# A change to a kernel

A Trainium2 kernel in raw Bass. Each change is traced through the code before it is run; then its result is given, and at the end why.

## The inputs

From the reference program:

~~~python
D_MODEL = 1024
BATCH = 1
SEQ = 256
DEPTH = 1
EPS = 1e-6
CONV_WIDTH = 4
MIX_WIDTH = 2 * D_MODEL
ATT_HEAD_DIM = 64
ATT_WIDTH = MIX_WIDTH // 4
ATT_HEADS = ATT_WIDTH // ATT_HEAD_DIM
Q_BLOCK = 128
SSD_HEAD_DIM = 64
SSD_WIDTH = MIX_WIDTH // 2
SSD_HEADS = SSD_WIDTH // SSD_HEAD_DIM
SSD_GROUPS = 2
SSD_STATE = 128
SSD_CHUNK = 128
SSD_CONV_DIM = SSD_WIDTH + 2 * SSD_GROUPS * SSD_STATE
DT_MIN = 0.001
DT_MAX = 0.1
LRU_WIDTH = MIX_WIDTH // 4
LRU_BLOCKS = 8
LRU_BLOCK_DIM = LRU_WIDTH // LRU_BLOCKS
LRU_C = 8.0
IN_SIZES = (ATT_WIDTH, ATT_WIDTH, ATT_WIDTH, ATT_WIDTH, ATT_HEADS,
            SSD_WIDTH, SSD_CONV_DIM, SSD_HEADS,
            LRU_WIDTH, LRU_WIDTH)
D_IN = sum(IN_SIZES)
DEPTH_2 = 2
MIX_WIDTH_2 = D_MODEL // 2
RET_HEAD_DIM = 128
RET_HEADS = MIX_WIDTH_2 // RET_HEAD_DIM
RET_CHUNK = 128
ROPE_BASE = 10000.0
RWKV_HEAD_DIM = 64
RWKV_HEADS = MIX_WIDTH_2 // RWKV_HEAD_DIM
DECAY_LORA = 64
AAA_LORA = 64
GATE_LORA = 128
CONV_WIDTH_2 = 3
N_GROUPS = 4
def setup_inputs(seed=0):
    out = dict(first_inputs(seed))
    for name, value in second_inputs(seed + 1).items():
        if name != "x":
            out[name + "_2"] = value
    return out
def setup_inputs(seed=0):
    import zlib
    import numpy as np
    out = dict(_drawn_inputs(seed))
    spreads = {}
    factors = {'q_norm_g': 7.177,
     'k_norm_g': 8.0,
     'ssd_conv_b': 2.712,
     'lru_b_a': 8.0,
     'lru_b_x': 8.0,
     'norm1_g_2': 4.027,
     'norm2_g_2': 4.43,
     'final_norm_g_2': 25.321,
     'b_ada_2': 3.425,
     'b_gate_2': 8.0,
     'ret_gn_g_2': 31.384,
     'rwkv_w_lora_2': 2.986,
     'rwkv_k_k_2': 200.0,
     'rwkv_k_a_2': 5.444,
     'rwkv_gn_g_2': 200.0,
     'b_router_group_2': 31.305,
     'b_router_expert_2': 21.041,
     'rwkv_w0_2': 3.062}
    for name, (base, spread) in spreads.items():
        noise = np.random.default_rng([zlib.crc32(name.encode()), seed]).standard_normal(out[name].shape)
        drawn = base * np.exp(spread * noise) if base else spread * noise
        out[name] = jnp.asarray(drawn.astype(out[name].dtype))
    for name, factor in factors.items():
        out[name] = (out[name] * factor).astype(out[name].dtype)
    return out
~~~

## The kernel

This version passes the check below. Parts that the changes do not touch are left out, as marked.

~~~python
import math
from collections import namedtuple
from contextlib import ExitStack
import numpy as np
import concourse.bass as bass
from concourse import mybir
F32 = mybir.dt.float32
I32 = mybir.dt.int32
ALU = mybir.AluOpType
ACT = mybir.ActivationFunctionType
AX = mybir.AxisListType
P = 128
S = 256
NT = S // P
D = 1024
ND = D // P
EPS = 1e-6
LAYERS = 2
A_H, A_D = 8, 64
# ... lines 20 to 52 left out
SLOTS = 3
SLAB = 4096
CAP = 32
QUAD = P // CAP
N_QUAD = N_E // QUAD
GROUP = QUAD * SLAB
# ... lines 59 to 98 left out
    at, out = 0, {}
# ... lines 100 to 103 left out
def chain(eng, sem, past=0):
# ... lines 105 to 112 left out
        self.nc, self.ctx, self.io = nc, ctx, io
# ... lines 114 to 118 left out
        at, n = self.columns[name]
# ... lines 120 to 126 left out
        for sem in reversed(sems):
# ... lines 128 to 139 left out
N_ADA = LAYERS * 6 * D // ADA_COLS
ROW_F, ROWS = 32, P
# ... lines 142 to 144 left out
    at = [COL_XBC + X_W, COL_XBC, COL_XBC + 512, COL_ZX, COL_ZX + 512, COL_Q, COL_Q + A_W, COL_XL,
          COL_Q + 2 * A_W, COL_Q + 3 * A_W, COL_ZL]
    return [w_in[:, :, a:a + 512] for a in at] + [w_out[:, 4 * r:4 * r + 4, :] for r in OUT_ROWS]
OUT_ROWS = (1, 2, 0, 3)
FIRST_TILES = [(-1, 0, ROW_F + A_H, None)]
# ... lines 150 to 174 left out
class First:
    def __init__(self, k, sem):
        self.k, self.nc, self.sem = k, k.nc, sem
        self.made = self.taken = self.rows = 0
    def slab(self, s, cols):
        n = SLAB // cols
        return self.k.ring[:, s % SLOTS, :].rearrange("p (k c) -> p k c", k=n)
    def wait_slab(self, pe, s):
        pe.wait_ge(self.sem.ring_loaded[s % SLOTS], 16 * (s // SLOTS + 1))
    def fill(self, pe, tiles):
        k, nc, sem = self.k, self.nc, self.sem
        while self.made < tiles * ND:
            t, j = self.made // ND, self.made % ND
            s, c, w, half = FIRST_TILES[t]
# ... lines 189 to 198 left out
            if half is None:
                ins = nc.tensor.matmul(k.ps[0:w, t % 2, 0:S], slab[:, j, c:c + w], k.u_in[:, j, :], start=j == 0, stop=j == ND - 1)
            else:
                ins = nc.tensor.matmul(k.ps[:, t % 2, 0:w], k.u_in[:, j, half * P:(half + 1) * P], slab[:, j, c:c + w],
# ... lines 203 to 207 left out
    def modulate(self, pe, steps):
        k, nc, sem = self.k, self.nc, self.sem
        for kind, g in steps:
            if kind == "turn":
                pe.wait_ge(sem.ada_stored, g + 1)
                rows = k.const("ident").rearrange("p (i c) -> p i c", c=32)[:, :, 0]
                for c in range(2):
                    ins = nc.tensor.matmul(k.ps[:, 7, 4 * c:4 * c + 4], k.ada_rows[:, c * P:(c + 1) * P], rows, start=True, stop=True)
                ins.then_inc(sem.mods_turned, 1)
                continue
# ... lines 218 to 225 left out
        k, nc, sem = self.k, self.nc, self.sem
# ... lines 227 to 234 left out
    def scale(self, dve, rows):
        k, nc, sem = self.k, self.nc, self.sem
        while self.rows < rows:
            n = self.rows
# ... lines 239 to 252 left out
            self.rows += 1
    def store(self, act, tiles):
        k, nc, sem = self.k, self.nc, self.sem
# ... lines 256 to 282 left out
def first_loads(k, f, block):
    nc, io, sem = k.nc, k.io, f.sem
    slabs = first_slabs(k)
    @block.sync
    def _(sp):
        def slab(s):
            if SLOTS <= s < RING_SLABS + SLOTS:
                sp.wait_ge(sem.tile_done, FIRST_LAST[s - SLOTS] + 1)
            elif s >= SLOTS:
                sp.wait_ge(sem.out_used, s - SLOTS - RING_SLABS + 1)
            n, c = slabs[s].shape[1:]
            sp.dma_start(k.ring[:, s % SLOTS, :].rearrange("p (k c) -> p k c", k=n), slabs[s]).then_inc(sem.ring_loaded[s % SLOTS], 16)
# ... lines 295 to 318 left out
def first_params(k, f, block):
    nc, io, sem = k.nc, k.io, f.sem
    tile_rows = lambda ap: ap.rearrange("(r c) -> r c", c=P)
    row = lambda name: tile_rows(io[name][0])
    taps = lambda name: io[name][0].rearrange("i (r c) -> (i r) c", c=P)
    parts = [("ssd_w", TAPS * N_C, taps("ssd_conv_w")), ("ssd_b", N_C, row("ssd_conv_b")), ("ssd_g", N_X, row("ssd_norm_g")),
             ("lru_w", TAPS * N_L, taps("lru_conv_w")), ("lru_b", N_L, row("lru_conv_b")), ("lru_b_a", N_L, row("lru_b_a")),
             ("lru_b_x", N_L, row("lru_b_x")), ("lru_lambda", N_L, row("lru_lambda")),
             ("q_norm", 1, io["q_norm_g"]), ("k_norm", 1, io["k_norm_g"])]
    at, cols, loads = ND, {"norm": k.cols[:, 0:ND]}, []
    for name, r, src in parts:
        cols[name] = k.cols[:, at:at + r]
        for c in range(0, P, src.shape[1]):
            loads.append((k.rows[at:at + r, c:c + src.shape[1]], src))
# ... lines 333 to 345 left out
    def _(pool):
# ... lines 347 to 355 left out
        pieces = [ada[l, g, j] for l in range(LAYERS) for g in range(N_ADA // LAYERS) for j in range(ND // ADA_ROWS)]
# ... lines 357 to 365 left out
    for l in range(LAYERS):
# ... lines 367 to 371 left out
def first_norm(k, f, block):
    nc, io, sem = k.nc, k.io, f.sem
    gain = k.cols[:, 0:ND]
    @block.scalar
    def _(act):
        act.dma_start(k.c_raw[:, :], io["c_2"][0].rearrange("(p j) -> p j", j=ND)).then_inc(sem.c_loaded, 16)
        act.dma_start(k.rows[0:ND, :], io["norm_g"][0].rearrange("(r c) -> r c", c=P)).then_inc(sem.norm_loaded, 16)
# ... lines 379 to 386 left out
        for t in range(NT):
            act.wait_ge(sem.x_loaded, 16 * NT)
            ins = nc.scalar.activation(k.x_junk[:, t, :], k.x_tok[:, t, :], ACT.Square, accum_out=k.x_rstd[:, t:t + 1])
# ... lines 390 to 399 left out
    def _(pe):
        pe.wait_ge(sem.ident_loaded, 16)
        pe.wait_ge(sem.norm_loaded, 16)
        nc.tensor.transpose(k.ps[:, 7, 0:ND], k.rows[0:ND, :], k.const("ident")[0:ND, 0:ND]).then_inc(sem.gain_turned, 1)
# ... lines 404 to 422 left out
def rotation_tables(k, f, dve):
    nc, sem = k.nc, f.sem
# ... lines 425 to 434 left out
    for dst, quarter in ((k.sin, 0.0), (k.cos, 0.25)):
# ... lines 436 to 438 left out
        for part in parts:
            step(nc.vector.scalar_tensor_tensor(dst[:, :], turns[:, :], -part, src[:, :], ALU.mult, ALU.add))
# ... lines 441 to 446 left out
def ssd_inputs(k, f, block):
    nc, sem, cols = k.nc, f.sem, f.cols
# ... lines 449 to 451 left out
    def _(pe):
# ... lines 453 to 456 left out
        nc.tensor.transpose(k.ps[:, 2, 0:n], k.rows[0:n, :], k.const("ident")[0:n, 0:n]).then_inc(sem.rows_turned, 1)
# ... lines 458 to 524 left out
    def _(dve):
        step = chain(dve, sem.sp_chain)
        n = f.n_rows
        rows = slice(0, ROW_F + A_H)
        y, e, w, w2 = (k.soft[rows, i, :] for i in range(4))
        sp = k.sp_rows[rows, :]
        dve.wait_ge(sem.small_loaded, 64)
        dve.wait_ge(sem.stored, 1)
        step(nc.vector.tensor_scalar(y, k.dtf[rows, :], k.row_p[rows, 0:1], k.row_p[rows, 1:2], ALU.add, ALU.mult))
# ... lines 534 to 541 left out
        step(nc.vector.tensor_scalar(e, sp, k.row_p[rows, 2:3], None, ALU.mult))
# ... lines 543 to 590 left out
def ssd_scan(k, f, block):
    nc, sem, cols = k.nc, f.sem, f.cols
# ... lines 593 to 640 left out
    def _(act):
# ... lines 642 to 663 left out
        for g in range(X_G):
            act.wait_ge(sem.gated, g + 1)
            nc.scalar.activation(square[:, g, :, :], z[:, 4 * g:4 * g + 4, :], ACT.Square).then_inc(sem.squared, 1)
# ... lines 667 to 715 left out
def attention(k, f, block):
    nc, sem, cols = k.nc, f.sem, f.cols
# ... lines 718 to 782 left out
    def _(act):
        f.store(act, T_XL)
        act.wait_ge(sem.stored, T_XL)
        for n, src in enumerate((kk, q)):
            nc.scalar.activation(k.qk_square[:, n, :], flat(src), ACT.Square).then_inc(sem.qk_squared, 1)
# ... lines 788 to 843 left out
    nc, sem, cols = k.nc, f.sem, f.cols
# ... lines 845 to 858 left out
    nc, sem = k.nc, f.sem
# ... lines 860 to 862 left out
        ins = nc.tensor.transpose(k.ps[:, 1, g * P:g * P + n], k.layer_rows[0:n, g, :], k.const("ident")[0:n, 0:n])
    ins.then_inc(sem.layer_rows_turned, 1)
def modulation(k, f, dve):
    nc, sem = k.nc, f.sem
# ... lines 867 to 869 left out
        ins = nc.vector.tensor_copy(k.layer_cols[:, g * P:g * P + n], k.ps[:, 1, g * P:g * P + n])
# ... lines 871 to 880 left out
def lru_and_out(k, f, block):
    nc, io, sem, cols = k.nc, k.io, f.sem, f.cols
# ... lines 883 to 887 left out
    def _(pe):
# ... lines 889 to 891 left out
        for n in range(2 * N_L):
# ... lines 893 to 897 left out
            if n == 5:
                pe.wait_ge(sem.out_copied, N_A)
                for j in range(ND):
                    for half in range(NT):
                        nc.tensor.matmul(k.ps[:, 3 + j // 2, j % 2 * S + half * P:j % 2 * S + (half + 1) * P],
                                         k.x_tok[:, half, j * P:(j + 1) * P], k.const("ident"),
                                         start=j % 2 == 0 and half == 0, stop=False, skip_group_check=True)
        ready = {0: (sem.ssd_ready, 1), 2: (sem.att_ready, 1), 3: (sem.lru_ready, 1)}
        for n, row in enumerate(OUT_ROWS):
# ... lines 907 to 910 left out
            for j in range(ND):
                for m in range(4):
                    ins = nc.tensor.matmul(k.ps[:, 3 + j // 2, j % 2 * S:(j % 2 + 1) * S], slab[:, m, j * P:(j + 1) * P],
                                           mix[:, 4 * row + m, :], start=False, stop=n == 3 and m == 3, skip_group_check=True)
# ... lines 915 to 949 left out
        sp, e, w1, w2, rate = (k.lru_small[:, i, :] for i in range(5))
# ... lines 951 to 981 left out
def first_memory(k):
    base = (k.nc.sbuf_base + 31) // 32 * 32
    end = [0]
    def at(name, kb, shape, dt=F32):
        end[0] = max(end[0], kb + math.prod(shape) / 256)
        return k.nc.alloc_sbuf_tensor_at(name, [P, *shape], dt, offset=base + int(kb * 1024))
# ... lines 988 to 993 left out
    k.ada_rows, k.rows, k.cols = at("ada_rows", 57.5, [256]), at("rows", 58.5, [P]), at("cols", 59, [P])
# ... lines 995 to 1001 left out
    k.layer_rows, k.pos = at("layer_rows", 67.75, [LAYERS * 2, P]), at("positions", 117.25, [S], I32)
# ... lines 1003 to 1021 left out
def first_block(k):
    nc = k.nc
    first_memory(k)
    one = [nc.alloc_semaphore(name=n) for n in FIRST_SIGNALS]
    ring = [nc.alloc_semaphore(name=f"ring{i}_loaded") for i in range(SLOTS)]
    ada = [nc.alloc_semaphore(name=f"ada{i}_loaded") for i in range(ADA_SLOTS)]
# ... lines 1028 to 1038 left out
STEPS = QUAD * SLAB // 8
def expert_rows(io, l, g, part, first=0, count=4):
    rows = io[("w_exp_gate_2", "w_exp_up_2", "w_exp_down_2")[g % 3]][l, part, g // 3, :, first:first + count, :, :]
    return rows.rearrange("p j e c -> p (j e c)")
def group_slot(k, g):
    return k.slots[:, (g + 1) % 2, :]
N_IN = 11
N_MIX = N_IN + 9 + 2
# ... lines 1047 to 1062 left out
IN_TILES = [(0, 0, P, None), (0, P, P, None)]
# ... lines 1064 to 1083 left out
def turn(nc, k, out, src, half, by="ident_64"):
    return nc.tensor.matmul(out, src, k.const(by)[half, :], start=True, stop=True)
class Layer:
    def __init__(self, k, l, sems):
        self.k, self.l, self.nc = k, l, k.nc
        self.sem = sems
        self.past = Past(*(n * l for n in SIGNALS.values()))
        self.made = self.taken = 0
    def slab(self, i, cols):
        n = SLAB // cols if cols > 2 * P else ND
        return self.k.ring[:, (self.l * N_MIX + i) % SLOTS, 0:n * cols].rearrange("p (k c) -> p k c", k=n)
    def wait_slab(self, pe, i):
        n = self.l * N_MIX + i
        pe.wait_ge(self.k.mix_loaded[n % SLOTS], 16 * (n // SLOTS + 1))
# ... lines 1098 to 1102 left out
    def products(self, pe, upto):
        k, nc = self.k, self.nc
        while self.made < upto:
            t, j = self.made // ND, self.made % ND
            s, c, w, half = IN_TILES[t]
# ... lines 1108 to 1116 left out
            if half is None:
                ins = nc.tensor.matmul(k.ps[:, IN_BANK[t], 0:S], slab[:, j, c:c + w], k.h[:, j, :],
                                       start=j == 0, stop=j == ND - 1)
            else:
                ins = nc.tensor.matmul(k.ps[:, IN_BANK[t], 0:w], k.h[:, j, half * P:(half + 1) * P], slab[:, j, c:c + w],
# ... lines 1122 to 1143 left out
def layer_params(k):
    io = k.io
    tile_rows = lambda ap: ap.rearrange("(r c) -> r c", c=P)
    where, loads, used = [], [], []
    for l in range(LAYERS):
        row = lambda name: tile_rows(io[name][l])
        parts = [("b_ada", 6 * ND, row("b_ada_2")), ("b_gate", 3 * ND, row("b_gate_2")),
                 ("norm1", ND, row("norm1_g_2")), ("norm2", ND, row("norm2_g_2")), ("mu", N_K, row("rwkv_mu_2")),
                 ("ret_g", N_M, row("ret_gn_g_2")), ("w0", N_M, row("rwkv_w0_2")), ("a0", N_M, row("rwkv_a0_2")),
                 ("k_k", N_M, row("rwkv_k_k_2")), ("k_a", N_M, row("rwkv_k_a_2")),
                 ("r_k", N_M, io["rwkv_r_k_2"][l].rearrange("(j h) c -> j (h c)", h=2)),
                 ("rwkv_g", N_M, row("rwkv_gn_g_2")),
                 ("conv_w", 3 * N_M, io["conv_w_2"][l].rearrange("i (r c) -> (i r) c", c=P)),
                 ("final", ND, tile_rows(io["final_norm_g_2"]))]
        at, place = 2 * P * l, {}
# ... lines 1159 to 1168 left out
def layer_loads(k, y, block):
    l, sem, past, io = y.l, y.sem, y.past, k.io
    slabs = mix_slabs_2(k, l)
    @block.sync
    def _(sp):
        def load(i):
            n = l * N_MIX + i
            kk, c = slabs[i].shape[1:]
            dst = k.ring[:, n % SLOTS, 0:kk * c].rearrange("p (k c) -> p k c", k=kk)
            sp.dma_start(dst, slabs[i]).then_inc(k.mix_loaded[n % SLOTS], 16)
# ... lines 1179 to 1184 left out
                    sp.wait_ge(sem.gate_done, past.gate_done + n * ND + 4 * (s + 1))
                else:
                    sp.wait_ge(sem.product_done, past.product_done + (n + 1) * ND)
            else:
                sp.wait_ge(sem.w_o_done, past.w_o_done + 4 * (i - N_IN - 9 + 1))
        def load_half(g, part):
            slot = group_slot(k, g)[:, part * GROUP // 2:(part + 1) * GROUP // 2]
            sp.dma_start(slot, expert_rows(io, l, g, part)).then_inc(sem.half_loaded[(g + 1) % 2][part][l], 16)
        def load_steps(g, part, first, count, loaded, back=0):
            at = part * GROUP // 2 + (first - back) * STEPS
            sp.dma_start(group_slot(k, g)[:, at:at + count * STEPS], expert_rows(io, l, g, part, first, count)
# ... lines 1196 to 1201 stand in the diff
            load(i)
        for dst, src in ((k.wa_lora[0:64, :], io["rwkv_w_lora_2"][l]), (k.wa_lora[64:P, :], io["rwkv_a_lora_2"][l]),
                         (k.g_lora[:, :], io["rwkv_g_lora_2"][l])):
            sp.dma_start(dst, src).then_inc(sem.lora_loaded, 16)
        for i in range(SLOTS, N_MIX - 2):
            left(i - SLOTS)
            load(i)
        sp.wait_ge(sem.y_done, past.y_done + NC)
        sp.wait_ge(sem.ret_ready, past.ret_ready + 1)
        sp.wait_ge(sem.conv_ready, past.conv_ready + 1)
# ... lines 1212 to 1235 stand in the diff
                    load_steps(g, part, 3, 1, sem.last_steps_loaded[2][l])
                else:
                    load_half(g, part)
def norm_in(k, y, block):
    nc, sem, past = k.nc, y.sem, y.past
    mod = k.mod[:, y.l, :]
    @block.scalar
    def _(act):
        if y.l == 0:
            nc.scalar.preload_act_table_set("natural_log_exp_and_others")
        squares(k, y, act)
# ... lines 1247 to 1270 left out
def router_weights(k, y, dve):
    sem = y.sem
    by_row = lambda a, n: a.rearrange("p (j o) -> p j o", o=1).broadcast_to([P, a.shape[1], n])
    mod_8 = k.const("mod_8").rearrange("p (o c) -> p o c", o=1).broadcast_to([P, 2 * ND, ND])
    for l in range(LAYERS):
        mod = k.mod[:, l, 3 * ND:5 * ND]
        dve.tensor_tensor(k.spread_mod[:, l, :, :], mod_8, by_row(mod, ND), ALU.mult)
        ins = dve.tensor_tensor(k.w_shift[:, l, :, :], k.w_router[:, l, :, :], by_row(mod[:, 0:ND], N_G + N_E), ALU.mult)
    ins.then_inc(sem.shift_ready, 1)
    dve.wait_ge(sem.shift_ready, 1)
    for l in range(LAYERS):
        gain = k.mod[:, l, 4 * ND:5 * ND]
        dve.tensor_tensor(k.w_router[:, l, :, :], k.w_router[:, l, :, :], by_row(gain, N_G + N_E), ALU.mult)
def router_products(k, y, pe):
    sem = y.sem
    pe.wait_ge(sem.shift_ready, 1)
    sums = k.ps[:, 7, 0:LAYERS * (N_G + N_E)]
    rows = k.ps[:, 7, 128:128 + LAYERS * 2 * ND]
# ... lines 1289 to 1291 left out
    at = k.columns["by_8"][0] + P - P // ND
    for j in range(ND):
        ins = pe.matmul(rows, k.consts[:, at - P // ND * j:at - P // ND * j + P], spread[:, :, j, :], start=False,
                        stop=j == ND - 1, skip_group_check=True)
    ins.then_inc(sem.shift_done, 1)
def router_constants(k, y, dve):
    sem = y.sem
    dve.wait_ge(sem.shift_done, 1)
    dve.tensor_tensor(k.b_router[:, :, :], k.b_router[:, :, :],
                      k.ps[:, 7, 0:LAYERS * (N_G + N_E)].rearrange("p (l c) -> p l c", l=LAYERS), ALU.add)
    dve.tensor_copy(k.row_mod[:, :, :, :].rearrange("p l n j -> p (l n j)"), k.ps[:, 7, 128:128 + LAYERS * 2 * ND]
# ... lines 1303 to 1306 left out
def squares(k, y, act):
    sem, past = y.sem, y.past
    for i in range(ND // 2):
# ... lines 1310 to 1312 left out
        act.activation(k.h[:, js, :], k.x[:, js, :], ACT.Square).then_inc(sem.squared, 1)
def mean_of_squares(k, y, pe):
    sem, past = y.sem, y.past
# ... lines 1316 to 1318 left out
        ins = pe.matmul(k.ps[:, 2, 0:S], k.const("mean_d"), k.h[:, j, :], start=j == 0, stop=j == ND - 1)
    ins.then_inc(sem.mean_done, 1)
def rwkv_inputs(k, y, block):
    nc, sem, past, cols = k.nc, y.sem, y.past, k.cols_2[y.l]
# ... lines 1323 to 1369 left out
    def _(act):
# ... lines 1371 to 1391 left out
        nc.scalar.activation(e[:, :, :], kh[:, :, :], ACT.Square).then_inc(sem.kk_sq, 1)
# ... lines 1393 to 1431 left out
        at = chunks(cs[:, :, :])
# ... lines 1433 to 1478 left out
    nc, sem, past = k.nc, y.sem, y.past
# ... lines 1480 to 1687 left out
def rwkv_norm(k, y, block):
    nc, sem, past, cols = k.nc, y.sem, y.past, k.cols_2[y.l]
# ... lines 1690 to 1704 left out
    def _(act):
        act.wait_ge(sem.y_stored, past.y_stored + NC)
        nc.scalar.activation(sq, y2, ACT.Square).then_inc(sem.rw_squared, 1)
# ... lines 1708 to 1725 left out
def retention(k, y, block):
    nc, sem, past, cols = k.nc, y.sem, y.past, k.cols_2[y.l]
    rot, tmp, sc, p = k.rot, k.rot_tmp, k.ret_scores, k.p_ret
    rows, sq, rstd = tmp[:, 0:4, :], tmp[:, 4:8, :], rot[:, 0:4, :]
# ... lines 1730 to 1760 left out
    def _(act):
# ... lines 1762 to 1764 left out
        nc.scalar.activation(banks(sq), k.ps[:, 2:4, :], ACT.Square).then_inc(sem.ret_squared, 1)
# ... lines 1766 to 1776 left out
    def _(dve):
# ... lines 1778 to 1792 left out
        at = k.columns["decay_0"][0]
# ... lines 1794 to 1798 left out
        nc.vector.tensor_tensor(banks(rows), k.ps[:, 2:4, :], banks(rstd), ALU.mult).then_inc(sem.ret_scaled, 1)
# ... lines 1800 to 1821 left out
def merge(k, y, block):
    nc, sem, past, cols = k.nc, y.sem, y.past, k.cols_2[y.l]
# ... lines 1824 to 1827 left out
    def _(pe):
        for n in range(3):
# ... lines 1830 to 1847 left out
            for j in range(ND):
                t = n * ND + j
                if t >= 4:
                    pe.wait_ge(sem.product_used, past.product_used + t - 3)
# ... lines 1852 to 1867 left out
        for j in range(ND):
# ... lines 1869 to 1873 left out
            for i in range(ND):
                pe.wait_ge(sem.product_used, past.product_used + 2 * ND + i + 1)
# ... lines 1876 to 1882 left out
    def _(act):
        for n in range(3):
            for j in range(ND):
                t, b = n * ND + j, BRANCHES[n] * ND + j
                act.wait_ge(sem.gate_done, past.gate_done + t + 1)
                if n:
                    act.wait_ge(sem.product_used, past.product_used + t - ND + 1)
                else:
                    act.wait_ge(sem.rwkv_ready, past.rwkv_ready + 1)
                nc.scalar.activation(gates[:, j, :], k.ps[:, t % 4, 0:S], ACT.Sigmoid,
                                     bias=cols["b_gate"][:, b:b + 1]).then_inc(sem.gate_stored, 1)
        nc.scalar.preload_act_table_set("natural_log_exp_and_others")
# ... lines 1895 to 1901 stand in the diff
        nc.scalar.activation(k.token_rstd[:, :], k.token_rstd[:, :], ACT.Ln, bias=k.eps[:, 0:1], scale=1.0 / D
                             ).then_inc(sem.ln_done, 1)
        act.wait_ge(sem.ln_done, past.ln_done + 2)
        nc.scalar.activation(k.token_rstd[:, :], k.token_rstd[:, :], ACT.Exp, scale=-0.5).then_inc(sem.rstd_done, 1)
    @block.vector
    def _(dve):
        for n in range(3):
            for j in range(ND):
                t = n * ND + j
                dve.wait_ge(sem.gate_stored, past.gate_stored + t + 1)
                dve.wait_ge(sem.product_done, past.product_done + t + 1)
                ps = k.ps[:, 4 + t % 4, 0:S]
                if n == 0:
                    nc.vector.tensor_tensor(merged[:, j, :], ps, gates[:, j, :], ALU.mult).then_inc(sem.product_used, 1)
                else:
                    nc.vector.tensor_tensor(gates[:, j, :], ps, gates[:, j, :], ALU.mult).then_inc(sem.merge_chain, 1)
                    dve.wait_ge(sem.merge_chain, past.merge_chain + t - ND + 1)
                    dve.wait_ge(sem.product_used, past.product_used + t - ND + 1)
                    nc.vector.tensor_tensor(merged[:, j, :], merged[:, j, :], gates[:, j, :], ALU.add
                                            ).then_inc(sem.product_used, 1)
# ... lines 1922 to 1931 left out
def rest_loads(k, y, sp):
    io, l, rest = k.io, y.l, y.sem.rest[y.l]
    wide = k.rest_wide
    with overflow(k, y, sp):
# ... lines 1936 to 1940 left out
        with sp.Fori(0, N_QUAD) as q:
            for i in range(QUAD):
                sp.wait_ge(rest.products, q * (2 * QUAD) + (2 * i + 2))
                for part in range(2):
                    half = [k.ring[:, n, part * SLAB // 2:(part + 1) * SLAB // 2].rearrange("p (j c) -> p j c", j=4)
                            for n in range(3)]
                    sp.dma_start(half[0], io["w_exp_gate_2"][l, part, q, :, :, i, :]).then_inc(rest.gate_loaded, 16)
                    sp.dma_start(half[1], io["w_exp_up_2"][l, part, q, :, :, i, :]).then_inc(rest.up_loaded, 16)
                    sp.dma_start(half[2], io["w_exp_down_2"][l, part, q, :, :, i, :]).then_inc(rest.down_loaded, 16)
        sp.wait_ge(rest.products, 2 * N_E + 2)
def rest_products(k, y, pe):
    nc, sem, past, rest = k.nc, y.sem, y.past, y.sem.rest[y.l]
# ... lines 1953 to 1986 left out
    nc, rest = k.nc, y.sem.rest[y.l]
# ... lines 1988 to 1994 left out
    nc, rest = k.nc, y.sem.rest[y.l]
# ... lines 1996 to 2019 left out
    nc, sem, past = k.nc, y.sem, y.past
# ... lines 2021 to 2028 left out
    nc, sem, past = k.nc, y.sem, y.past
# ... lines 2030 to 2032 left out
    top, index, mask, rank, weight, rest = k.top, k.index, k.mask, k.rank, k.weight, k.rest
# ... lines 2034 to 2103 left out
        ins = dve.tensor_tensor(k.pick[:, q % 2, t, :, :], slot, number, ALU.is_equal)
    ins.then_inc(y.sem.picked, 1)
def router_rest(k, y, dve):
    nc, sem, past = k.nc, y.sem, y.past
# ... lines 2108 to 2126 left out
def experts(k, y, block):
    nc, sem, past, l = k.nc, y.sem, y.past, y.l
    rows, act_buf, gu, gu_t, y_rows = k.gathered, k.silu_rows, k.gu, k.gu_t, k.y_rows
# ... lines 2130 to 2133 left out
    @block.tensor
    def _(pe):
        def gather(q):
            pe.wait_ge(sem.picked, past.picked + q + 1)
            for b, left in enumerate((sem.rows_left, sem.rows_right)):
                if q >= 1:
                    pe.wait_ge(left, (past.rows_left, past.rows_right)[b] + q)
                for j in range(4 * b, 4 * b + 4):
                    for t in range(NT):
                        ins = nc.tensor.matmul(k.ps[:, 2 + b, j % 4 * P:(j % 4 + 1) * P], h2_tok[:, t, j, :],
                                               picks[:, q % 2, t, :], start=t == 0, stop=t == NT - 1)
# ... lines 2145 to 2152 stand in the diff
                r = slice(i * CAP, (i + 1) * CAP)
                ins = nc.tensor.matmul(k.ps[r, bank, :], left[:, at + j, r], rows[:, i, :], start=at + j == 0,
                                       stop=last and j == 3)
            return ins
        def four(bank, left, half, at, last):
            for j in range(4):
                ins = step_of_four(bank, left, half, at, j, last)
            return ins
        def turn_weights(q):
            pe.wait_ge(sem.weighted, past.weighted + q + 1)
            pe.wait_ge(sem.rows_left, past.rows_left + min(q + 2, N_QUAD))
# ... lines 2164 to 2166 left out
        def scatter_rows(q, tiles):
            for j in tiles:
                if j % 4 == 0:
                    pe.wait_ge(sem.y_rows_stored, past.y_rows_stored + 2 * q + j // 4 + 1)
# ... lines 2171 to 2176 left out
        pe.wait_ge(sem.tokens_copied, past.tokens_copied + 1)
        gather(0)
        for q in range(N_QUAD):
            if q == N_QUAD - 1:
                rest_products(k, y, pe)
            if q:
                pe.wait_ge(sem.y_rows_stored, past.y_rows_stored + 2 * q)
            halves = [[group_slot(k, 3 * q + n)[:, i * GROUP // 2:(i + 1) * GROUP // 2] for i in range(2)] for n in range(3)]
            for half, ready in enumerate((sem.rows_left, sem.rows_right)):
                loaded(3 * q, half)
                pe.wait_ge(ready, (past.rows_left, past.rows_right)[half] + q + 1)
# ... lines 2188 to 2195 stand in the diff
            for half in range(2):
                loaded(3 * q + 1, half)
                four(1, rows[:, q % 2, :, :], halves[1][half], 4 * half, half == 1).then_inc(sem.halves_used, 1)
            if q + 1 < N_QUAD:
                if q:
                    pe.wait_ge(sem.scatter_ready, past.scatter_ready + q)
                gather(q + 1)
            pe.wait_ge(sem.gu_done, past.gu_done + q + 1)
            for f in range(N_F):
                ins = nc.tensor.transpose(k.ps[:, 0, f * P:(f + 1) * P], gu_cols[:, f, :], k.const("ident"))
            ins.then_inc(sem.gu_turned, 1)
# ... lines 2207 to 2224 stand in the diff
                pe.wait_ge(sem.last_steps_loaded[0][l], 16)
                for j in range(4):
                    if j >= 2:
                        pe.wait_ge(sem.last_steps_loaded[j - 1][l], 16)
                    ins = step_of_four(0, gu_t, halves[2][1], 0, j, True)
                    if j == 0:
                        pe.wait_ge(sem.scatter_ready, past.scatter_ready + q + 1)
                        scatter_rows(q, range(4))
                ins.then_inc(sem.halves_used, 1)
                scatter_rows(q, range(4, ND))
    @block.scalar
    def _(act):
        def take_rows(q):
            act.wait_ge(sem.gathered, past.gathered + 2 * q + 2)
            for j in range(4, ND):
                ins = nc.scalar.activation(rows[:, q % 2, j, :], k.ps[:, 3, j % 4 * P:(j % 4 + 1) * P], ACT.Identity,
# ... lines 2241 to 2248 left out
        for q in range(N_QUAD):
            if q == N_QUAD - 1:
                rest_activations(k, y, act)
            act.wait_ge(sem.halves_used, past.halves_used + 6 * q + 2)
            if q:
                act.wait_ge(sem.gu_done, past.gu_done + q)
            nc.scalar.activation(act_buf[:, :], k.ps[:, 0, :], ACT.Silu).then_inc(sem.act_done, 1)
# ... lines 2256 to 2259 left out
            act.wait_ge(sem.halves_used, past.halves_used + 6 * q + 5)
            if q:
                act.wait_ge(sem.scattered, past.scattered + q)
            nc.scalar.activation(out[:, 0:512], k.ps[:, 1, :], ACT.Copy).then_inc(sem.y_rows_stored, 1)
            act.wait_ge(sem.halves_used, past.halves_used + 6 * q + 6)
            nc.scalar.activation(out[:, 512:D], k.ps[:, 0, :], ACT.Copy).then_inc(sem.y_rows_stored, 1)
    @block.vector
    def _(dve):
        def take_rows(q):
            dve.wait_ge(sem.gathered, past.gathered + 2 * q + 1)
            for j in range(4):
                ins = nc.vector.tensor_scalar(rows[:, q % 2, j, :], k.ps[:, 2, j * P:(j + 1) * P], gain[:, j:j + 1],
# ... lines 2272 to 2282 left out
        for q in range(N_QUAD):
            if q == N_QUAD - 1:
                rest_sums(k, y, dve)
            dve.wait_ge(sem.act_done, past.act_done + q + 1)
            dve.wait_ge(sem.halves_used, past.halves_used + 6 * q + 4)
            if q:
                dve.wait_ge(sem.gu_turned, past.gu_turned + q)
            nc.vector.tensor_tensor(gu[:, :], act_buf[:, :], k.ps[:, 1, :], ALU.mult).then_inc(sem.gu_done, 1)
            if q + 1 < N_QUAD:
                take_rows(q + 1)
            dve.wait_ge(sem.gathered, past.gathered + 2 * q + 2)
            weigh(q)
            dve.wait_ge(sem.gu_turned, past.gu_turned + q + 1)
            if q:
                dve.wait_ge(sem.halves_used, past.halves_used + 6 * q)
            nc.vector.tensor_copy(gu_t[:, :, :].rearrange("p f c -> p (f c)"), k.ps[:, 0, :]).then_inc(sem.gu_t_ready, 1)
# ... lines 2299 to 2304 left out
def memory_map(k):
    base = (k.nc.sbuf_base + 31) // 32 * 32
    def at(name, kb, shape, dt=F32):
        return k.nc.alloc_sbuf_tensor_at(name, [P, *shape], dt, offset=base + int(kb * 1024))
# ... lines 2309 to 2318 left out
    k.gram = at("gram", 48, [NC, 2, N_M, 2, CHUNK])
    k.m, k.inv = at("m_target", 64, [NC, N_M, CHUNK]), at("inverse", 68, [NC, 2, N_M, CHUNK])
    k.z, k.block_m = at("z_inv", 76, [NC, N_M, CHUNK]), at("level_blocks", 80, [2, NC, N_M, CHUNK])
    k.x_rhs, k.u = at("x_rhs", 88, [N_M, CHUNK]), at("u_neg", 89, [NC, N_M, CHUNK])
    k.s0, k.kb_tok = at("states", 93, [NC, N_M, CHUNK]), at("kb_tok", 97, [2, NC - 1, N_M, CHUNK])
    k.p_ret = at("p_ret", 103, [4 * N_M, S])
    k.v_ret = k.p_ret[:, 8:12, :].rearrange("p (t j) s -> p t (j s)", t=NT)
    k.rot, k.rot_tmp = at("rotated", 28, [8, S]), at("rot_tmp", 36, [8, S])
    k.v_mean = at("v_mean", 50.5, [NT * R_H, 1])
    k.ret_scores = at("ret_scores", 44, [R_H, 3 * P])
    k.p_conv, k.conv_in = at("p_conv", 58, [3 * N_M, S]), at("conv_in", 70, [N_M, S + 2])
    k.gates, k.merged = at("gates", 20, [ND, S]), at("merged", 28, [ND, S])
# ... lines 2331 to 2336 stand in the diff
    k.y_rows = at("y_rows", 28, [ND, P])
    k.y_tok = at("y_tok", 8, [NT, D])
    small = 0
    k.logits = at("logits", small, [NT, N_G + N_E])
    k.rest = at("rest", small + 0.5, [NT, P])
    for n, name in enumerate(("hit", "mask", "rank", "weight")):
        k.router_small.append(at(name, small + 1.5 + n / 4, [NT, N_E]))
    k.hit, k.mask, k.rank, k.weight = k.router_small
    k.chosen = [at(f"chosen{i}", small + 2.5 + i / 4, [NT, N_E]) for i in range(2)]
    k.top = [at(f"top{i}", small + 3 + i / 32, [NT, 1]) for i in range(3)]
# ... lines 2347 to 2353 stand in the diff
    k.rest_gate, k.rest_gu = at("gate_act", 93, [2, 2, S]), at("gate_up", 97, [2, 2, S])
    assert base + RING_AT + 4 * SLOTS * SLAB <= k.nc.sbuf_usable_end, (base, k.nc.sbuf_usable_end)
SIGNALS = dict(
    squared=4, mean_done=1, ln_done=2, rstd_done=2, scaled=8, h_ready=8, lora_loaded=48, tile_done=40, shifted=14,
    stored=26, kept=14, squashed=2, wa_done=1, g_done=1, kk_sq=1, w_sig=1, a_sig=1, kk_sum=1, kk_done=1,
    kk_clamped=1, kk_ln=1, kk_rstd=1, bonus_in=1, bonus_sum=1, bonus_ready=1, v_turned=1, v_ready=1, g_stored=1,
    used=3, exps=3, ends_ready=1, keys_ready=1, vec_chain=6, m_done=1, m_stored=1, inv_in=1, inv_ready=4, inv_t_in=4,
    inv_t_ready=4, block_ready=5, gram_done=4, gram_masked=4, kb_turned=1, kb_stored=1, z_done=10, z_stored=10,
    upd_done=10, level_done=10, x_done=4, x_stored=4, u_done=4, u_stored=4, s_done=3, s_stored=3, y_done=4,
    y_stored=4, rw_squared=1, rw_var=1, rw_ln=1, rw_rstd=1, rw_chain=2, rwkv_ready=1,
    rotated=1, scores_done=1, decayed=1, out_done=1, ret_centred=1,
# ... lines 2365 to 2375 stand in the diff
    k.sin, k.cos = k.sb("sin", [P, S]), k.sb("cos", [P, S])
    k.mod = k.sb("mod", [P, LAYERS, 6 * ND])
    k.keep = k.sb("one_less_mu", [P, LAYERS, N_K])
    k.layer_cols = k.sb("layer_cols", [P, LAYERS * 2 * P])
    k.wa_lora, k.g_lora = k.sb("wa_lora", [P, MW]), k.sb("g_lora", [P, MW])
    k.w_router = k.sb("w_router", [P, LAYERS, ND, N_G + N_E])
    k.b_router = k.sb("b_router", [P, LAYERS, N_G + N_E])
    k.row_mod = k.sb("row_mod", [P, LAYERS, 2, ND])
    k.rest_t = k.sb("rest_t", [P, S])
    k.overflow = k.sb("overflow", [1, 1], I32)
    k.router_small = []
def second_block(k):
    nc, io = k.nc, k.io
    memory_map(k)
    k.mix_loaded = [nc.alloc_semaphore(name=f"mix_slot{i}_loaded") for i in range(SLOTS)]
    sems = Signals(*(nc.alloc_semaphore(name=n) for n in SIGNALS),
                   [[[nc.alloc_semaphore(name=f"expert_slot{i}_half{b}_loaded_layer{l}") for l in range(LAYERS)]
# ... lines 2393 to 2399 stand in the diff
        for l in range(LAYERS):
            y = Layer(k, l, sems)
            layer_loads(k, y, block)
            norm_in(k, y, block)
            rwkv_inputs(k, y, block)
            rwkv_chunks(k, y, block)
            rwkv_norm(k, y, block)
            retention(k, y, block)
            merge(k, y, block)
            router(k, y, block)
            experts(k, y, block)
            add_experts(k, y, block)
        finish(k, Layer(k, LAYERS, sems), block)
def finish(k, y, block):
    nc, io, sem, past = k.nc, k.io, y.sem, y.past
# ... lines 2415 to 2417 left out
    def _(act):
        squares(k, y, act)
# ... lines 2420 to 2453 left out
def program(nc, io):
    with ExitStack() as ctx:
# ... lines 2456 to 2461 left out
        k.mods = k.sb("mods", [P, LAYERS * 6 * ND])
        k.rstd = k.sb("rstd", [P, S])
        k.ps = ctx.enter_context(nc.psum_tensor("ps", [P, 8, 512], F32))
        kept(k)
        k.ring = nc.alloc_sbuf_tensor_at("ring", [P, SLOTS, SLAB], F32, offset=(nc.sbuf_base + 31) // 32 * 32 + RING_AT)
# ... lines 2467 to 2476 left out
def kernel(**inputs):
# ... lines 2478 to 2483 left out
    a = arrays["w_ada_2"].reshape(LAYERS, P, ND // ADA_ROWS, ADA_ROWS, N_ADA // LAYERS, ADA_COLS)
    arrays["w_ada_2"] = np.ascontiguousarray(a.transpose(0, 4, 2, 1, 3, 5)).reshape(
        LAYERS, N_ADA // LAYERS, ND // ADA_ROWS, P, ADA_ROWS * ADA_COLS)
    for name in ("w_exp_gate_2", "w_exp_up_2"):
        a = arrays[name].reshape(LAYERS, N_QUAD, QUAD, P, 2, 4, FF)
        arrays[name] = np.ascontiguousarray(a.transpose(0, 4, 1, 3, 5, 2, 6))
    a = arrays["w_exp_down_2"].reshape(LAYERS, N_QUAD, QUAD, P, N_F, 2, D // 2)
    arrays["w_exp_down_2"] = np.ascontiguousarray(a.transpose(0, 5, 1, 3, 4, 2, 6))
    io = {name: nc.dram_tensor(f"in_{name}", a.shape, mybir.dt.from_np(a.dtype), kind="ExternalInput").ap()
          for name, a in arrays.items()}
    io["out"] = nc.dram_tensor("out", (1, S, D), F32, kind="ExternalOutput").ap()
    io["expert_weights"] = nc.dram_tensor("expert_weights", (N_E, S), F32, kind="Internal").ap()
# ... lines 2496 to 2498 left out
~~~

## The check

Each version is built for the chip and then run in the instruction-level simulator with its race detector on. The run must end, and the outputs must be finite and agree with the reference within bounds. A version can fail by a data race, a semaphore race, a deadlock, NaN or inf, wrong values, a read of memory that it has not written, or a refusal by the build. The simulator fills memory that was never written with NaN and refuses most reads of bytes that still belong to an earlier tile.

## Change 1, to the kernel above

~~~diff
--- before.py
+++ after.py
@@ -1196,6 +1196,8 @@
                          ).then_inc(loaded, 16)
         def load_gates(i):
             load_steps(0, i // 2, i % 2 * 2, 2, sem.half_loaded[1][i // 2][l])
+        def load_early(row):
+            sp.dma_start(k.early_rows[:, row - 2, :], expert_rows(io, l, 0, 0, row, 1)).then_inc(sem.early_loaded, 16)
         for i in range(SLOTS):
             if l:
                 sp.wait_ge(sem.halves_used, past.halves_used - 2)
@@ -1212,24 +1214,41 @@
         load_gates(0)
         for part in range(2):
             load_half(1, part)
-        sp.dma_start(k.spare_slot[:, :], expert_rows(io, l, 2, 0, 0, 1)).then_inc(sem.spare_loaded[l], 16)
+        sp.dma_start(k.spare_slot[:, :], expert_rows(io, l, 2, 0, 0, 1)).then_inc(sem.spare_loaded, 16)
         for i in range(N_MIX - 2, N_MIX):
             left(i - SLOTS)
             load(i)
         for i in range(SLOTS):
             left(N_MIX - SLOTS + i)
-            load_gates(1 + (N_MIX * (l + 1) + i) % SLOTS)
+            free = (N_MIX * (l + 1) + i) % SLOTS
+            if free:
+                load_gates(1 + free)
+            else:
+                load_steps(2, 0, 1, 2, sem.spare_loaded, -1)
+            if i == 0:
+                sp.wait_ge(sem.product_used, past.product_used + 3 * ND)
+                load_early(2)
+        load_early(3)
         for g in range(2, N_GROUPS):
             if g == N_GROUPS - 3:
                 rest_loads(k, y, sp)
             for part in range(2):
                 if g == 2 and part == 0:
                     sp.wait_ge(sem.first_steps_used, past.first_steps_used + 1)
-                    load_steps(g, part, 1, 1, sem.half_loaded[1][0][l], 1)
-                    sp.wait_ge(sem.halves_used, past.halves_used + 1)
-                    load_steps(g, part, 2, 2, sem.half_loaded[1][0][l], 1)
+                    load_steps(g, 0, 3, 1, sem.half_loaded[1][0][l], 3)
+                    sp.wait_ge(sem.first_steps_used, past.first_steps_used + 2)
+                    sp.dma_start(group_slot(k, g)[:, STEPS:2 * STEPS], expert_rows(io, l, g, 1, 0, 1)
+                                 ).then_inc(sem.half_loaded[1][0][l], 16)
+                    continue
+                if g == 2:
+                    sp.wait_ge(sem.first_steps_used, past.first_steps_used + 3)
+                    load_steps(g, 1, 1, 2, sem.half_loaded[1][1][l], 1)
+                    sp.wait_ge(sem.halves_used, past.halves_used + 2)
+                    load_steps(g, 1, 3, 1, sem.half_loaded[1][1][l], 1)
                     continue
                 sp.wait_ge(sem.halves_used, past.halves_used + 2 * (g - 2) + part + 1)
+                if g == 4 and part == 0:
+                    sp.wait_ge(sem.first_steps_used, past.first_steps_used + 4)
                 if g == N_GROUPS - 1 and part == 1:
                     load_steps(g, part, 0, 2, sem.last_steps_loaded[0][l])
                     load_steps(g, part, 2, 1, sem.last_steps_loaded[1][l])
@@ -1895,7 +1914,7 @@
         for b in range(2):
             act.wait_ge(sem.x_turned, past.x_turned + b + 1)
             for t in range(NT):
-                ins = nc.scalar.activation(k.squares[:, b, t, :], k.ps[:, 4 + 2 * t + b, :], ACT.Square,
+                ins = nc.scalar.activation(k.squares[b][:, t, :], k.ps[:, 4 + 2 * t + b, :], ACT.Square,
                                            accum_out=k.square_sums[:, b, t:t + 1])
         ins.then_inc(sem.token_sums, 1)
         act.wait_ge(sem.token_sum, past.token_sum + 1)
@@ -2145,8 +2164,8 @@
                 ins.then_inc(sem.gathered, 1)
         def loaded(g, part):
             s = (g + 1) % 2
-            more = 1 if s == 1 and part == 0 and g >= 2 else 0
-            pe.wait_ge(sem.half_loaded[s][part][l], 16 * (g // 2 + 1 + s + more))
+            more = (0 if g == 0 else 1, 1 if g == 0 else 2)[part] if s == 1 else 0
+            pe.wait_ge(sem.half_loaded[s][part][l], 16 * (g // 2 + 1 + more))
         def step_of_four(bank, left, half, at, j, last, back=0):
             rows = half[:, (j - back) * STEPS:(j - back + 1) * STEPS].rearrange("p (e c) -> p e c", e=QUAD)
             for i in range(QUAD):
@@ -2188,8 +2207,16 @@
                 if q == 0 and half == 0:
                     for j in range(2):
                         step_of_four(0, rows[:, 0, :, :], halves[0][0], 0, j, False).then_inc(sem.first_steps_used, 1)
+                    pe.wait_ge(sem.early_loaded, past.early_loaded + 32)
                     for j in range(2, 4):
-                        ins = step_of_four(0, rows[:, 0, :, :], halves[0][0], 0, j, False)
+                        ins = step_of_four(0, rows[:, 0, :, :], k.early_rows[:, j - 2, :], 0, j, False, j)
+                    ins.then_inc(sem.halves_used, 1)
+                    continue
+                if q == 0:
+                    for j in range(4):
+                        ins = step_of_four(0, rows[:, 0, :, :], halves[0][1], 4, j, True)
+                        if j == 1:
+                            ins.then_inc(sem.first_steps_used, 1)
                     ins.then_inc(sem.halves_used, 1)
                     continue
                 four(0, rows[:, q % 2, :, :], halves[0][half], 4 * half, half == 1).then_inc(sem.halves_used, 1)
@@ -2207,18 +2234,26 @@
             turn_weights(q)
             pe.wait_ge(sem.gu_t_ready, past.gu_t_ready + q + 1)
             if q == 0:
-                pe.wait_ge(sem.spare_loaded[l], 16)
+                pe.wait_ge(sem.spare_loaded, past.spare_loaded + 32)
                 loaded(2, 0)
                 for j in range(4):
                     half = k.spare_slot if j == 0 else group_slot(k, 2)
-                    ins = step_of_four(1, gu_t, half[:, :], 0, j, True, 0 if j == 0 else 1)
+                    ins = step_of_four(1, gu_t, half[:, :], 0, j, True, (0, -1, -1, 3)[j])
                 ins.then_inc(sem.halves_used, 1)
             else:
                 loaded(3 * q + 2, 0)
                 four(1, gu_t, halves[2][0], 0, True).then_inc(sem.halves_used, 1)
             if q < N_QUAD - 1:
                 loaded(3 * q + 2, 1)
-                four(0, gu_t, halves[2][1], 0, True).then_inc(sem.halves_used, 1)
+                if q == 0:
+                    for j in range(4):
+                        half = group_slot(k, 2) if j == 0 else halves[2][1]
+                        ins = step_of_four(0, gu_t, half[:, :], 0, j, True, -1 if j == 0 else 1)
+                        if j == 0:
+                            ins.then_inc(sem.first_steps_used, 1)
+                    ins.then_inc(sem.halves_used, 1)
+                else:
+                    four(0, gu_t, halves[2][1], 0, True).then_inc(sem.halves_used, 1)
                 pe.wait_ge(sem.scatter_ready, past.scatter_ready + q + 1)
                 scatter_rows(q, range(ND)).then_inc(sem.scattered, 1)
             else:
@@ -2331,6 +2366,7 @@
     k.h2, k.h2_tok = at("h2", 102, [ND, S]), at("h2_tok", 8, [NT, ND, P])
     k.pick, k.scatter = at("pick", 3.5, [2, NT, QUAD, CAP]), at("scatter", 32, [2, S])
     k.spare_slot = at("spare_slot", 36, [STEPS])
+    k.early_rows = at("early_expert_rows", 20, [2, STEPS])
     k.gathered = at("gathered", 16, [2, ND, P])
     k.silu_rows, k.gu = at("silu_rows", 24, [FF]), at("gate_up_rows", 34, [FF])
     k.gu_t = at("gate_up_turned", 26, [N_F, P])
@@ -2347,7 +2383,7 @@
     k.index, k.prob = at("index", small + 3 + 3 / 32, [NT, 1]), at("prob", small + 3 + 4 / 32, [NT, 1])
     k.group, k.grp_exp = at("group", small + 3 + 5 / 32, [NT, N_G]), at("grp_exp", small + 3 + 6 / 32, [NT, N_G])
     k.slots = at("expert_slots", 44.25, [2, GROUP])
-    k.squares = at("squares", 20, [2, NT, 512])
+    k.squares = [at("squares0", 16, [NT, 512]), at("squares1", 3.5, [NT, 512])]
     k.square_sums, k.token_rstd = at("square_sums", 44, [2, NT]), at("token_rstd", 44 + 1 / 32, [NT])
     k.w_shift, k.spread_mod = at("w_shift", 36, [LAYERS, ND, N_G + N_E]), at("spread_mod", 40, [LAYERS, 2 * ND, ND])
     k.rest_wide = at("expert_weights_wide", 59.5, [N_E, S])
@@ -2365,11 +2401,11 @@
     ret_squared=1, ret_var=1, ret_ln=1, ret_rstd=1, ret_chain=7, ret_scaled=1, ret_ready=1, zeros=2, conv_ready=1,
     gate_done=24, gate_stored=24, product_done=24, product_used=24, merge_chain=16, w_o_done=8, x_added=8,
     logits_done=1, grp_in=1, grp_out=1, exp_in=1, exp_out=1, scatter_ready=8, router_chain=21,
-    gathered=16, halves_used=48, first_steps_used=2, act_done=8, gu_done=8, gu_turned=8, gu_t_ready=8, y_rows_stored=16,
+    gathered=16, halves_used=48, first_steps_used=4, spare_loaded=32, early_loaded=32, act_done=8, gu_done=8, gu_turned=8, gu_t_ready=8, y_rows_stored=16,
     scattered=7, sums_done=4, x_updated=8, final_turned=0, final_left=0, final_right=0, final_stored=0,
     shift_ready=0, shift_done=0, x_turned=2, token_sums=1, token_sum=1, tokens_copied=1, mask_ready=1, ranks_done=1,
     picked=8, weights_ready=1, scatter_turned=8, rows_left=8, rows_right=8, weight_chain=10, weighted=8)
-Signals = namedtuple("Signals", [*SIGNALS, "half_loaded", "last_steps_loaded", "spare_loaded", "rest"])
+Signals = namedtuple("Signals", [*SIGNALS, "half_loaded", "last_steps_loaded", "rest"])
 Past = namedtuple("Past", SIGNALS)
 Rest = namedtuple("Rest", "saved gate_loaded up_loaded down_loaded products activations sums")
 def kept(k):
@@ -2393,7 +2429,6 @@
                      for b in range(2)] for i in range(2)],
                    [[nc.alloc_semaphore(name=f"expert_last_steps{i}_loaded_layer{l}") for l in range(LAYERS)]
                     for i in range(3)],
-                   [nc.alloc_semaphore(name=f"expert_spare_slot_loaded_layer{l}") for l in range(LAYERS)],
                    [Rest(*(nc.alloc_semaphore(name=f"rest_{n}_layer{l}") for n in Rest._fields))
                     for l in range(LAYERS)])
     with nc.Block() as block:
~~~

### Trace

1. Hunks in order.
 - `load_early`: SP DMA into `early_rows`, semaphore `early_loaded`.
 - SP: the spare DMA now counts on a shared `spare_loaded`. Ring slot 0's place gets group 2 part 0 steps 1 and 2. The group 2 loads are reordered, and group 4 gets an extra wait.
 - ACT `squares` becomes a list of two tensors.
 - `loaded`: new `more` values.
 - PE q=0 gate: steps 2 and 3 come from `early_rows`, with `first_steps_used` inside half 1.
 - PE q=0 down: new `back` values and a fourth `first_steps_used`.
 - Memory map: `early_rows` at 20 KiB, `squares0` at 16, `squares1` at 3.5.
 - `SIGNALS`, `Signals` and the allocation list are edited.

2. Geometry. `STEPS` = 4*4096/8 = 2048 floats = 8 KiB, and `GROUP` is 64 KiB, or 8 step positions. `slots` at 44.25 puts slot 0 at 44.25..108.25 and slot 1 at 108.25..172.25. Even groups use slot 1. `RING_AT` is not printed. The old pairing of `left` with `load_gates(1 + ring slot)` fits ring slots 0, 1, 2 lying on positions 2-3, 4-5, 6-7 of slot 1. The slab released by `left(19+i)` sits in slot (22l+19+i)%3, equal to `free` = (22(l+1)+i)%3. For l=0, `free` runs 1,2,0; for l=1, 2,0,1. Each value occurs once per layer.

3. Does the new ring-slot-0 load land where it is read? `load_steps(2, 0, 1, 2, sem.spare_loaded, -1)` gives at = 2*STEPS, so steps 1,2 go to positions 2,3. PE reads with `(0, -1, -1, 3)[j]`: j=1 at position 2, j=2 at 3, j=3 at 0, j=0 from the spare slot. Step 3 is loaded with back 3, at position 0. All four match.

4. Group 2 part 1. Step 0 goes to `[STEPS:2*STEPS]`, position 1, and is read with back -1 at j=0, position 1. Steps 1,2 with back 1 go to positions 4,5; step 3 goes to 6. PE reads `halves[2][1]` with back 1: j=1,2,3 at 4,5,6. These match.

5. Are the overwritten bytes free? Position 0 waits `first_steps_used` 1, after gate step 0. Position 1 waits 2. Positions 4,5 wait 3, attached to j==1 of half 1, which reads position 5. Position 6 waits `halves_used` 2. The Trainium skill's TensorE page says matmuls start and complete in program order, so the last matmul's increment covers the earlier ones. Group 4 part 0 overwrites 0..3 after `halves_used` 5 (part 0 of group 2) and `first_steps_used` 4 (position 1). Group 4 part 1 waits `halves_used` 6. Closed.

6. Counts on `half_loaded[1][0]`: `load_gates(0)` gives 16, and `load_gates(1)` never happens now. Group 2 adds 32, total 48; group 4 makes 64. `loaded`: g=0 waits 16, g=2 waits 16*(1+1+1)=48, g=4 waits 64, g=22 waits 16*13=208, which is 48 plus ten loads. On `half_loaded[1][1]`: `load_gates(2)` and `(3)` give 32, group 2 makes 64, group 4 makes 80. Waits: 16*(0+1+1)=32, 16*(2+2)=64, 16*(3+2)=80. For odd groups `more` is 0: g=1 waits 16, as before.

7. Can a later DMA satisfy an earlier wait? The skill's DMA page warns about two DMAs in flight sharing a semaphore. Group 2's first increment on `[1][0]` is issued after `first_steps_used` 1, so PE has passed its wait for 16. On `[1][1]` the first one follows `first_steps_used` 3, past the wait for 32. Group 4's increments follow PE's reads of group 2. `spare_loaded` gets 16+16 per layer and is waited at past+32; `early_loaded` likewise. Both waits need every DMA of the layer, and layer 1 issues its own only after `y_done` of layer 1, which is later on the same PE queue. Closed.

8. `early_rows` occupies 20..36: row 0 at 20..28 is exactly `gates`, row 1 at 28..36 exactly `merged`. `load_early(2)` waits `product_used` past+24; the final increment sits on the add that reads `gates[:, 7, :]`, so DVE has finished with it. `load_early(3)` follows `left(21)`, which waits `w_o_done` past+4*(21-20+1)=8, every w_o tile. PE has then finished reading `merged`. Lines 1922 to 1931 of DVE's merge tail are left out, so whether they touch `gates` again is not visible.

9. Who writes 20..36 before PE reads the early rows? `gathered[1]` (20..24) needs `gather(1)`, issued on PE after both gate halves. `silu_rows` (24..26) waits `halves_used` 2. `gu` (34..36) follows `act_done`; `gu_t` (26..28) follows `gu_turned`; `y_rows` (28..32) waits `halves_used` 5. `scatter` (32..34): `turn_weights(0)` comes after `gu_turned` on PE, and `weigh(0)` after `gu_done` on DVE. The old `squares` at 20..28 would have collided, and it is moved. `rows[:, 0]` at 16..20 is outside the early rows. Closed on the printed lines.

10. Moved `squares`: [NT, 512] is 4 KiB, so 16..20 and 3.5..7.5. `k.squares[b][:, t, :]` has the source's [128, 512] shape. At 16..20 is `gathered[0]`, written later in experts. At 3.5..5.5 is `pick`; small router tensors end near 3.22 and `h2_tok` starts at 8. Is `pick` written before the squares finish? It comes at the end of the router, and `token_sums` sits on the last activation, with ACT strict FIFO per the skill. DVE's wait on it is in left-out lines, though `token_sum` must derive from it. Earlier tenants such as branch inputs would be PE operands already consumed before `x_turned`. Their addresses are not printed.

11. Deadlock. SP at i==0 waits `product_used` 24, which needs slabs up to 19; all of them, and 20 and 21, are already issued. PE signals `first_steps_used` 1,2 before waiting for `early_loaded`, whose DMAs precede SP's group 2 waits. PE's wait for 48 needs SP loads gated only by steps 1,2. PE's wait for 64 on part 1 needs `first_steps_used` 3 and `halves_used` 2, both earlier on PE. SP's wait for `first_steps_used` 4 comes after group 3's loads, gated by `halves_used` 3 and 4, from group 1. No cycle.

12. Bookkeeping. `first_steps_used` gets 2+1+1 = 4 per layer. The per-layer spare list leaves both the namedtuple and its arguments. Two semaphores go and two arrive. In each new PE branch the two `then_inc` calls land on different matmuls. `early_rows[:, j-2, :]` with back=j slices 0:STEPS. `start`/`stop` match `four`: gate start at at+j==0, stop at half 1 j==3; down starts and stops within its half.

13. Weighing: the riskiest new access is the early DMA over `gates` and `merged`, closed by `sp.wait_ge(sem.product_used, past.product_used + 3 * ND)` and by `left(21)`. The remaining doubt is the moved `squares1`, whose earlier tenants are unprinted. The forecast is a pass.

Verdict before the run: it passes the check (chance of passing: 84 in 100).

### Result

The version passed the check.

## Why change 1 passed

A near version failed with a data race:

~~~text
RaceCondition: Single-core race (core 0)
WRITE(expert_slots_2488) without proper synchronization with prior op READ(expert_slots_2488) which is PE instruction #2587, but this WRITE is only synchronized with PE instructions through #2586. The current op is SDMA packets on HWDGE queue of SP (qSPDynamicHW) engines 0,1,2,3,4,5,6,7,8,9,10,11,12,13,14,15 (#117 on engine 0).
[cut]
~~~

From that version to this one:

~~~diff
--- before.py
+++ after.py
@@ -1248,4 +1248,6 @@
                     continue
                 sp.wait_ge(sem.halves_used, past.halves_used + 2 * (g - 2) + part + 1)
+                if g == 4 and part == 0:
+                    sp.wait_ge(sem.first_steps_used, past.first_steps_used + 4)
                 if g == N_GROUPS - 1 and part == 1:
                     load_steps(g, part, 0, 2, sem.last_steps_loaded[0][l])
@@ -2248,4 +2250,6 @@
                         half = group_slot(k, 2) if j == 0 else halves[2][1]
                         ins = step_of_four(0, gu_t, half[:, :], 0, j, True, -1 if j == 0 else 1)
+                        if j == 0:
+                            ins.then_inc(sem.first_steps_used, 1)
                     ins.then_inc(sem.halves_used, 1)
                 else:
@@ -2398,5 +2402,5 @@
     gate_done=24, gate_stored=24, product_done=24, product_used=24, merge_chain=16, w_o_done=8, x_added=8,
     logits_done=1, grp_in=1, grp_out=1, exp_in=1, exp_out=1, scatter_ready=8, router_chain=21,
-    gathered=16, halves_used=48, first_steps_used=3, spare_loaded=32, early_loaded=32, act_done=8, gu_done=8, gu_turned=8, gu_t_ready=8, y_rows_stored=16,
+    gathered=16, halves_used=48, first_steps_used=4, spare_loaded=32, early_loaded=32, act_done=8, gu_done=8, gu_turned=8, gu_t_ready=8, y_rows_stored=16,
     scattered=7, sums_done=4, x_updated=8, final_turned=0, final_left=0, final_right=0, final_stored=0,
     shift_ready=0, shift_done=0, x_turned=2, token_sums=1, token_sum=1, tokens_copied=1, mask_ready=1, ranks_done=1,
~~~

The tightest point is position 1 of slot 1. Change 1 puts group 2, part 1, step 0 there (`group_slot(k, g)[:, STEPS:2 * STEPS]`), inside the first half of the slot. PE reads it only at the start of the second down product. Group 4 part 0 overwrites positions 0 to 3, and its ordinary wait is `halves_used` past+5, signalled by the last matmul of the first down product, before that read.

The line that holds is `sp.wait_ge(sem.first_steps_used, past.first_steps_used + 4)`. Its fourth increment sits on the last j == 0 matmul of the second down product. The Trainium skill's TensorE page says matmuls complete in program order, so this covers all four reads.

The near version lacks exactly this wait, its increment and the count of 4. Its message has an SP queue DMA writing `expert_slots`, ordered with PE only through #2586, against a read by #2587. Likely #2586 ends the first down product and #2587 is the first j == 0 matmul of the second; the ids are not mapped to lines. The deciding rule, from the message, is that a DMA write must be synchronized with every earlier read of its bytes by a compute instruction, as here PE's matmul; the positions and counts come from the code.

On a chip. No chip run of this version is shown, and a pass in the simulator leaves that open.

The trace in hindsight. The forecast was right. Step 5 decided it: group 4 part 0 waits for "`halves_used` 5 (part 0 of group 2) and `first_steps_used` 4 (position 1)", and the near version kept the first of these waits and raced for want of the second. Steps 3, 4 and 6 recount correctly: positions 2, 3, 0 and 1, 4, 5, 6; waits 16, 48, 64, 208 and 32, 64, 80. Step 8 left the merge tail open, and step 10 rested on unprinted lines for the order of `token_sum`, the placing of `pick` and the earlier tenants of the moved `squares`. The pass settles these in the simulator only. Step 13 ranked the early rows riskiest; the near run shows that position 1 was where a missing wait raced.

To carry over. When one half's step is parked in the other half's region of a reused slot, recheck the next overwrite of that region. Its wait must cover the last read of the parked step, not only the last read of the region's usual half.
